# Final phase rework: four-deep buffering of the expert-row loads, the pair sum moved to the Pool engine, stores queued after all loads, and a new scratch tile for the last RMS norm

A Trainium2 kernel in raw Bass, reviewed for correctness before it was run.

## The reference

~~~python
import jax, jax.numpy as jnp
from jax import lax
import numpy as np
D_MODEL = 1024
BATCH = 1
SEQ = 128
DEPTH = 1
DEC_BATCH = 1
DEC_SEQ = 512
PAST_LEN = 128
GRID_W = 64
N_HEADS = 8
QK_NOPE = 64
QK_ROPE = 32
V_HEAD = 64
Q_LORA = 256
KV_LORA = 128
ROPE_AXIS = QK_ROPE // 2
ROPE_BASE = 10000.0
ATTN_SCALE = (QK_NOPE + QK_ROPE) ** -0.5
Q_BLOCK = 128
D_CONV = D_MODEL
CONV_W = 3
N_GROUPS = 4
EXP_PER_GROUP = 8
N_EXPERTS = N_GROUPS * EXP_PER_GROUP
TOP_K = 2
D_EXPERT = 256
EPS = 1e-6
IN_COLS = 3 * D_CONV + Q_LORA + KV_LORA + QK_ROPE + 2 * D_MODEL
kernel_name = "hybrid_dit_conv_mla_hmoe_step"
def rmsnorm(x, g):
    xf = x.astype(jnp.float32)
    r = lax.rsqrt(jnp.mean(xf * xf, axis=-1, keepdims=True) + EPS)
    return (xf * r).astype(x.dtype) * g
def axial_rope_tables(n_tokens):
    rows = n_tokens // GRID_W
    row = jnp.repeat(jnp.arange(rows), GRID_W).astype(jnp.float32)
    col = jnp.tile(jnp.arange(GRID_W), rows).astype(jnp.float32)
    inv = 1.0 / (ROPE_BASE ** (jnp.arange(0, ROPE_AXIS, 2, dtype=jnp.float32) / ROPE_AXIS))
    ang = jnp.stack([row[:, None] * inv, col[:, None] * inv], axis=1)
    return jnp.cos(ang), jnp.sin(ang)
def apply_axial_rope(x, cos, sin):
    shp = x.shape
    half = ROPE_AXIS // 2
    xr = x.reshape(shp[:-1] + (2, 2, half))
    x1, x2 = xr[..., 0, :], xr[..., 1, :]
    bshape = (shp[1],) + (1,) * (x.ndim - 3) + (2, half)
    cs = cos.reshape(bshape).astype(x.dtype)
    sn = sin.reshape(bshape).astype(x.dtype)
    out = jnp.stack([x1 * cs - x2 * sn, x2 * cs + x1 * sn], axis=-2)
    return out.reshape(shp)
def attend(q_nope, q_rope, k_nope, k_rope, v):
    b, n = q_nope.shape[0], q_nope.shape[1]
    nb = n // Q_BLOCK
    qn = jnp.moveaxis(q_nope.reshape(b, nb, Q_BLOCK, N_HEADS, QK_NOPE), 1, 0)
    qr = jnp.moveaxis(q_rope.reshape(b, nb, Q_BLOCK, N_HEADS, QK_ROPE), 1, 0)
    def block(args):
        qn_b, qr_b = args
        s = (jnp.einsum('bqhd,bkhd->bhqk', qn_b, k_nope)
             + jnp.einsum('bqhr,bkr->bhqk', qr_b, k_rope)) * ATTN_SCALE
        p = jax.nn.softmax(s.astype(jnp.float32), axis=-1).astype(v.dtype)
        return jnp.einsum('bhqk,bkhd->bqhd', p, v)
    o = lax.map(block, (qn, qr))
    return jnp.moveaxis(o, 0, 1).reshape(b, n, N_HEADS * V_HEAD)
def mixer(h, lw, rope, ctx_ckv, ctx_krope):
    b, n, _ = h.shape
    proj = h @ lw['w_in']
    sizes = [D_CONV, D_CONV, D_CONV, Q_LORA, KV_LORA, QK_ROPE, D_MODEL, D_MODEL]
    idx = [int(s) for s in np.cumsum(sizes)[:-1]]
    bg, cg, u_in, cq_raw, ckv_raw, kr, g_conv, g_mla = jnp.split(proj, idx, axis=-1)
    u = jnp.pad(cg * u_in, ((0, 0), (1, 1), (0, 0)))
    w = lw['conv_w']
    conv = u[:, :-2] * w[0] + u[:, 1:-1] * w[1] + u[:, 2:] * w[2]
    y_conv = (bg * conv) @ lw['w_conv_out']
    q = (rmsnorm(cq_raw, lw['q_norm']) @ lw['w_uq']).reshape(b, n, N_HEADS, QK_NOPE + QK_ROPE)
    q_nope, q_rope = q[..., :QK_NOPE], q[..., QK_NOPE:]
    ckv = rmsnorm(ckv_raw, lw['kv_norm'])
    if rope is not None:
        q_rope = apply_axial_rope(q_rope, rope[0], rope[1])
        kr = apply_axial_rope(kr, rope[0], rope[1])
    if ctx_ckv is not None:
        ckv_all = jnp.concatenate([ckv, ctx_ckv.astype(ckv.dtype)], axis=1)
        kr_all = jnp.concatenate([kr, ctx_krope.astype(kr.dtype)], axis=1)
    else:
        ckv_all, kr_all = ckv, kr
    m = ckv_all.shape[1]
    kv = (ckv_all @ lw['w_ukv']).reshape(b, m, N_HEADS, QK_NOPE + V_HEAD)
    k_nope, v_h = kv[..., :QK_NOPE], kv[..., QK_NOPE:]
    y_mla = attend(q_nope, q_rope, k_nope, kr_all, v_h) @ lw['w_o']
    merged = jax.nn.sigmoid(g_conv) * y_conv + jax.nn.sigmoid(g_mla) * y_mla
    return merged @ lw['w_mix_out'], ckv, kr
def hier_moe(h, lw):
    shp = h.shape
    t = h.reshape(-1, D_MODEL)
    p_grp = jax.nn.softmax((t @ lw['w_grp']).astype(jnp.float32), axis=-1)
    p_g, g_idx = lax.top_k(p_grp, 1)
    e_logits = (t @ lw['w_exp']).astype(jnp.float32).reshape(-1, N_GROUPS, EXP_PER_GROUP)
    sel = jnp.take_along_axis(e_logits, g_idx[:, :, None], axis=1)[:, 0]
    p_e = jax.nn.softmax(sel, axis=-1)
    top_w, top_i = lax.top_k(p_e, TOP_K)
    top_w = p_g * top_w / jnp.sum(top_w, axis=-1, keepdims=True)
    glob = g_idx * EXP_PER_GROUP + top_i
    combine = jnp.sum(jax.nn.one_hot(glob, N_EXPERTS, dtype=jnp.float32) * top_w[..., None], axis=1)
    combine = combine.astype(h.dtype)
    a = jnp.einsum('td,edf->tef', t, lw['w_up'])
    g = jnp.einsum('td,edf->tef', t, lw['w_gate'])
    act = jax.nn.silu(g) * a * combine[:, :, None]
    out = jnp.einsum('tef,efd->td', act, lw['w_down'])
    return out.reshape(shp)
def block(x, cond, lw, rope, ctx_ckv, ctx_krope):
    mod = jax.nn.silu(cond) @ lw['w_ada'] + lw['b_ada']
    shift1, scale1, gate1, shift2, scale2, gate2 = jnp.split(mod, 6, axis=-1)
    h = rmsnorm(x, lw['norm1']) * (1 + scale1) + shift1
    y, ckv, kr = mixer(h, lw, rope, ctx_ckv, ctx_krope)
    x = x + gate1 * y
    h = rmsnorm(x, lw['norm2']) * (1 + scale2) + shift2
    x = x + gate2 * hier_moe(h, lw)
    return x, ckv, kr
def setup_inputs(seed: int = 0) -> dict:
    key = jax.random.key(seed)
    ks = jax.random.split(key, 32)
    f32 = jnp.float32
    def nrm(k, shape, scale):
        return jax.random.normal(k, shape, f32) * scale
    def gain(k, shape):
        return 1.0 + 0.05 * jax.random.normal(k, shape, f32)
    L = DEPTH
    return {
        'x_prompt': nrm(ks[0], (BATCH, SEQ, D_MODEL), 1.0),
        'x_sample': nrm(ks[1], (DEC_BATCH, DEC_SEQ, D_MODEL), 1.0),
        'cache_ckv': nrm(ks[2], (DEC_BATCH, DEPTH, PAST_LEN, KV_LORA), 1.0),
        'cache_krope': nrm(ks[3], (DEC_BATCH, DEPTH, PAST_LEN, QK_ROPE), 1.0),
        'c': nrm(ks[4], (DEC_BATCH, D_MODEL), 1.0),
        'c_ctx': nrm(ks[5], (D_MODEL,), 1.0),
        'norm1': gain(ks[6], (L, D_MODEL)),
        'w_ada': nrm(ks[7], (L, D_MODEL, 6 * D_MODEL), D_MODEL ** -0.5),
        'b_ada': nrm(ks[8], (L, 6 * D_MODEL), 0.02),
        'w_in': nrm(ks[9], (L, D_MODEL, IN_COLS), D_MODEL ** -0.5),
        'conv_w': nrm(ks[10], (L, CONV_W, D_CONV), CONV_W ** -0.5),
        'w_conv_out': nrm(ks[11], (L, D_CONV, D_MODEL), D_CONV ** -0.5),
        'q_norm': gain(ks[12], (L, Q_LORA)),
        'w_uq': nrm(ks[13], (L, Q_LORA, N_HEADS * (QK_NOPE + QK_ROPE)), Q_LORA ** -0.5),
        'kv_norm': gain(ks[14], (L, KV_LORA)),
        'w_ukv': nrm(ks[15], (L, KV_LORA, N_HEADS * (QK_NOPE + V_HEAD)), KV_LORA ** -0.5),
        'w_o': nrm(ks[16], (L, N_HEADS * V_HEAD, D_MODEL), (N_HEADS * V_HEAD) ** -0.5),
        'w_mix_out': nrm(ks[17], (L, D_MODEL, D_MODEL), D_MODEL ** -0.5),
        'norm2': gain(ks[18], (L, D_MODEL)),
        'w_grp': nrm(ks[19], (L, D_MODEL, N_GROUPS), D_MODEL ** -0.5),
        'w_exp': nrm(ks[20], (L, D_MODEL, N_EXPERTS), D_MODEL ** -0.5),
        'w_up': nrm(ks[21], (L, N_EXPERTS, D_MODEL, D_EXPERT), D_MODEL ** -0.5),
        'w_gate': nrm(ks[22], (L, N_EXPERTS, D_MODEL, D_EXPERT), D_MODEL ** -0.5),
        'w_down': nrm(ks[23], (L, N_EXPERTS, D_EXPERT, D_MODEL), D_EXPERT ** -0.5),
        'final_norm': gain(ks[24], (D_MODEL,)),
    }
def reference(x_prompt, x_sample, cache_ckv, cache_krope, c, c_ctx, norm1, w_ada, b_ada,
              w_in, conv_w, w_conv_out, q_norm, w_uq, kv_norm, w_ukv, w_o, w_mix_out,
              norm2, w_grp, w_exp, w_up, w_gate, w_down, final_norm):
    rope = axial_rope_tables(x_sample.shape[1])
    xp, xs = x_prompt, x_sample
    ckv_states, krope_states = [], []
    for l in range(DEPTH):
        lw = {
            'norm1': norm1[l], 'w_ada': w_ada[l], 'b_ada': b_ada[l], 'w_in': w_in[l],
            'conv_w': conv_w[l], 'w_conv_out': w_conv_out[l], 'q_norm': q_norm[l],
            'w_uq': w_uq[l], 'kv_norm': kv_norm[l], 'w_ukv': w_ukv[l], 'w_o': w_o[l],
            'w_mix_out': w_mix_out[l], 'norm2': norm2[l], 'w_grp': w_grp[l],
            'w_exp': w_exp[l], 'w_up': w_up[l], 'w_gate': w_gate[l], 'w_down': w_down[l],
        }
        xp, ckv_p, kr_p = block(xp, c_ctx, lw, None, None, None)
        ckv_states.append(ckv_p)
        krope_states.append(kr_p)
        xs, _, _ = block(xs, c[:, None, :], lw, rope, cache_ckv[:, l], cache_krope[:, l])
    y_prompt = rmsnorm(xp, final_norm)
    y_sample = rmsnorm(xs, final_norm)
    new_ckv = jnp.stack(ckv_states, axis=1)
    new_krope = jnp.stack(krope_states, axis=1)
    return (y_prompt, y_sample, new_ckv, new_krope)
_drawn_inputs = setup_inputs
def setup_inputs(seed=0):
    import zlib
    import numpy as np
    out = dict(_drawn_inputs(seed))
    spreads = {}
    factors = {'cache_ckv': 3.464, 'cache_krope': 5.759, 'q_norm': 8.0}
    for name, (base, spread) in spreads.items():
        noise = np.random.default_rng([zlib.crc32(name.encode()), seed]).standard_normal(out[name].shape)
        drawn = base * np.exp(spread * noise) if base else spread * noise
        out[name] = __import__('jax').numpy.asarray(drawn.astype(out[name].dtype))
    for name, factor in factors.items():
        out[name] = (out[name] * factor).astype(out[name].dtype)
    return out
~~~

## The kernel before

This version passed the check below.

Parts that the change does not touch are left out, as marked.

~~~python
from contextlib import ExitStack
import numpy as np
import concourse.bass as bass
from concourse import mybir
ALU = mybir.AluOpType
ACT = mybir.ActivationFunctionType
AXX = mybir.AxisListType.X
F32 = mybir.dt.float32
F32R = mybir.dt.float32r
BF16 = mybir.dt.bfloat16
U32 = mybir.dt.uint32
I32 = mybir.dt.int32
P = 128
D = 1024
KD = D // P
N_SAMPLE, N_PROMPT, N_PAST = 512, 128, 128
T = N_SAMPLE + N_PROMPT
NT = T // P
NTS = N_SAMPLE // P
HALF = T // 2
NH, NOPE, ROPE, VH = 8, 64, 32, 64
QK = NOPE + ROPE
QL, KVL = 256, 128
LAT = QL + KVL + ROPE
KEYS = N_SAMPLE + N_PAST
NKT = KEYS // P
ALLK = KEYS + N_PROMPT
SCALE = float(QK) ** -0.5
GRID_W = 64
NG, EPG = 4, 8
NE = NG * EPG
DE = 256
EPS = 1e-6
PIECE = 2048
C_BG, C_CG, C_U, C_LAT = 0, D, 2 * D, 3 * D
C_GC = C_LAT + LAT
C_GM = C_GC + D
FAR = 1 << 16
BIG = 1e30
X_MAX = 2 * ((2 * T // P - 1 + 1) // 2)
TILES = NE + X_MAX + 2
K_ID, K_TRI, K_ONE = 0, 128, 256
K_SEL = 384
K_COS, K_SIN = 640, 704
K_IOTA = 768
K_SLOT = K_IOTA + TILES
K_REV = K_SLOT + P
K_VAL = K_REV + NE
K_MULT = K_VAL + 4 * NT
K_EVEN = K_MULT + NT - 1
K_N = K_EVEN + X_MAX // 2
def constants():
# ... lines 53 to 62 left out
    for k, f in ((K_COS, np.cos), (K_SIN, np.sin)):
        c[:, k:k + 64] = f(ang).reshape(NTS, P, 16).transpose(1, 0, 2).reshape(P, 64)
    c[:, K_IOTA:K_IOTA + TILES] = np.arange(TILES)
    c[:, K_SLOT:K_SLOT + P] = np.arange(P)
# ... lines 67 to 73 left out
def build(nc, io):
    es = ExitStack()
    def sem(name):
        return es.enter_context(nc.semaphore(name))
    placed = []
    def sb(name, shape, dt=F32, scope=None):
        placed.append(int(np.prod(shape[1:])) * (2 if dt == BF16 else 4))
        return (scope or es).enter_context(nc.sbuf_tensor(name, shape, dt))
    H2D = nc.dram_tensor("h2_rows", [T, D], F32, kind="Internal").ap()
    YD = nc.dram_tensor("expert_rows", [2 * T, D], F32, kind="Internal").ap()
    MODD = nc.dram_tensor("mod_parts", [4, 6 * D], F32, kind="Internal").ap()
    MODS = nc.dram_tensor("mod_rows", [2, 4 * D], F32, kind="Internal").ap()
# ... lines 86 to 89 left out
    gain1 = sb("gain1", [P, KD, 2])
    stat = sb("stat", [P, 96])
    cond4 = sb("cond4", [P, KD, 4], F32R)
    stg = [sb(f"stg{i}", [4, 256]) for i in range(2)]
# ... lines 94 to 108 left out
    RINGS = 8 * PIECE * 4 + 2 * KD * T * 4
# ... lines 110 to 131 left out
    V = sb("V", [P, NKT + 1, NH * VH], scope=part2)
# ... lines 133 to 158 left out
    xgT = [[sb(f"xgT{i}{h}", [P, KD, P], F32R) for h in range(2)] for i in range(2)]
    yo = [sb(f"yo{i}", [P, D]) for i in range(2)]
    actT = [sb(f"actT{h}", [P, 2, P], F32R) for h in range(2)]
    sa = [sb(f"sa{i}", [P, DE]) for i in range(2)]
    act_v = [sb(f"act_v{i}", [P, DE]) for i in range(2)]
    behind_p6 = sb("behind_p6", [P, 512])
    lg36 = sb("lg36", [NG + NE, T])
    lg = sb("lg", [P, NT, NG + NE])
    hot = sb("hot", [P, 2, NT, NE])
    tile_hot = sb("tile_hot", [P, 2 * NT, TILES])
    mask = sb("mask", [P, NT, NE], BF16)
    r_t = sb("r_t", [P, 2, NT, NE])
    r_gs, r_ge, r_gh = (sb(f"r_g{i}", [P, NT, NG]) for i in range(3))
    r5 = [sb(f"r5_{i}", [P, NT]) for i in range(8)]
    r10 = [sb(f"r10_{i}", [P, 2, NT]) for i in range(6)]
    r_k = sb("r_k", [P, NE, NT - 1])
    r_x = [sb(f"r_x{i}", [P, NE]) for i in range(4)]
    r_e = sb("r_e", [P, X_MAX])
    val = sb("val", [P, 2, NT, 3])
    wh = [sb(f"wh{i}", [P, PIECE], F32R) for i in range(3)]
    wl = [sb(f"wl{i}", [P, PIECE], F32R) for i in range(3)]
    gate2 = sb("gate2", [P, 2, D])
    assert sum(placed) >= RINGS
    x1 = sb("x1", [P, NT, D])
    gate1 = sb("gate1", [P, 2, D])
    sq2 = sb("sq2", [P, D])
    p7 = ExitStack()
    wr = [[sb(f"wraw{k}{i}", [P, PIECE], scope=p7) for i in range(2)] for k in range(2)]
    early = ExitStack()
    h2T = sb("h2T", [P, KD, T], scope=early)
    early.close()
    wr += [[sb(f"wraw2{i}", [P, PIECE], scope=p7) for i in range(2)]]
    p7.close()
    p8 = ExitStack()
    ya = [sb(f"ya{i}", [P, 2, D], scope=p8) for i in range(2)]
    yt = [sb(f"yt{i}", [P, D], scope=p8) for i in range(2)]
    fn_b = sb("fn_b", [P, D], scope=p8)
    p8.close()
    pair = [es.enter_context(nc.psum_tensor(f"pair{i}", [P, 1024], F32)) for i in range(4)]
    bank = [pair[i // 2][:, i % 2 * 512:(i % 2 + 1) * 512] for i in range(8)]
    s_cst, s_vec, s_bc, s_cache, s_mod1, s_n2, s_fn = (sem(n) for n in (
        "cst_in", "vec_in", "norms_in", "cache_in", "mod1_in", "norm2_in", "fnorm_in"))
    s_parts, s_msum, s_mods, s_g1, s_sh2, s_g2 = (sem(n) for n in (
        "mod_parts_in", "mod_sum", "mod_rows_w", "gate1_in", "shift2_in", "gate2_in"))
    x_in = [sem(f"x_in{i}") for i in range(NT)]
    x_again = [sem(f"x_again{i}") for i in range(NT)]
    raw_in = [sem(f"raw_in{i}") for i in range(4)]
    hi_done, lo_done, piece_used = sem("hi_done"), sem("lo_done"), sem("piece_used")
    dchain, achain = sem("dve_chain"), sem("act_chain")
    s_ukv_v = sem("w_ukv_v_in")
    s_vT, c_vT, s_cond2, s_cond = sem("vT_ps"), sem("vT_sb"), sem("cond2"), sem("cond4_rdy")
    stg_ready = sem("stg_ready")
    mod_w = [sem(f"mod_w{i}") for i in range(2)]
    s_rms0, s_xn, s_xT, s_xTe = sem("rms0"), sem("xn"), sem("xT_ps"), sem("xT_sb")
    s_m1T, s_aff, s_hhi, s_hlo = sem("mod1T_ps"), sem("h_affine"), sem("h_hi"), sem("h_lo")
    s_lat, s_rmsl, s_latn, s_lT, s_lTh, s_lTe = (sem(n) for n in (
        "lat_ps", "rms_lat", "lat_norm", "latT_ps", "latT_hi", "latT_sb"))
    s_kr = sem("k_rope_sb")
    s_q, s_qr, s_tq, s_tqe, s_kv, s_kve = (sem(n) for n in (
        "q_ps", "q_roped", "qT_ps", "qT_sb", "kv_ps", "kv_sb"))
    s_sc, s_mx, s_ex, s_pn, s_tp, s_pe, s_pv, s_oh, s_ol = (sem(n) for n in (
        "scores", "neg_max", "exps", "probs", "pT_ps", "pT_sb", "pv", "o_hi", "o_lo"))
    blk_done, blk_free, mod_c = sem("conv_done"), sem("conv_free"), sem("mod_c")
    gate_done, gate_free, y_done, y_free = sem("gate_done"), sem("gate_free"), sem("y_done"), sem("y_free")
    s_mhi, s_mlo, s_mlo2 = sem("merged_hi"), sem("merged_lo"), sem("merged_lo_last")
    s_mix, s_mixe = sem("mix_ps"), sem("mix_sb")
    s_rms2, s_h2T, s_h2Te = sem("rms2"), sem("h2T_ps"), sem("h2T_sb")
    s_h2g, s_h2 = sem("h2_scaled"), sem("h2_tok")
    h2_w = [sem(f"h2_w{i}") for i in range(2)]
    s_wr, s_lg, s_lgT = sem("router_w_in"), sem("logits_ps"), sem("logitsT_ps")
    s_lge, s_lgTe = sem("logits_sb"), sem("logitsT_sb")
    s_gx, s_dx, s_mask, s_pos = sem("grp_exp"), sem("top2_exp"), sem("mask_rdy"), sem("pos_ps")
    s_tri, s_hots, s_lists, s_rdy = sem("tri_rdy"), sem("hots_rdy"), sem("lists_ps"), sem("lists_rdy")
    s_extra, s_gx_in, s_dx_in = (sem(n) for n in ("extra_rdy", "grp_shift", "top2_diff"))
    s_atg, s_ats = sem("at_g_rdy"), sem("at_s_rdy")
    s_latw = sem("lat_w")
    turns = {nc.sync: sem("sp_turns"), nc.gpsimd: sem("pool_turns"), nc.scalar: sem("act_turns")}
    w_done = [[sem(f"moe_{what}_{k}") for k in "abc"] for what in ("hi", "lo", "used")]
    wr_in = [[sem(f"moe_raw_{k}{i}") for i in range(2)] for k in "abc"]
    s_tr, s_xgh, s_xgl, s_si, s_act, s_at, s_aT, s_aTh, s_ya, s_yd, s_xg0 = (sem(n) for n in (
        "xgT_ps", "xgT_hi", "xgT_lo", "silu_up", "act_rdy", "actT_ps", "actT_sb", "actT_hi", "y_lower", "y_upper", "xg_zeroed"))
    gat, sct = ([sem(f"{n}{i}") for i in range(2)] for n in ("gathered", "scattered"))
    ya_in = [sem(f"ya_in{i}") for i in range(2)]
    y_out = [sem(f"y_out{i}") for i in range(2)]
    s_x2, s_sq3, s_rms3, s_yt = sem("x2_rdy"), sem("sq3"), sem("rms3"), sem("yt_rdy")
    def v3(t, k, c):
        return t[:, 0:k * c].rearrange("p (k c) -> p k c", k=k)
    def halves(p):
        return [bank[2 * p + h][:, 0:HALF] for h in range(2)]
    def both(p):
        return pair[p][:, :].rearrange("p (h c) -> p h c", h=2)[:, :, 0:HALF]
    w_in = io["w_in"][0]
    ID5 = cst[0:5, K_SEL:K_SEL + 2 * P]
    RQ, RKV, R2, R3 = 8, 16, 40, 56
    kcol = [0, 128, 256, 384, 640, 512]
    stream = [0, 0, 0, 0, 1]
    spans = [(0, N_SAMPLE, 0), (N_SAMPLE, T, 1)]
    POOL_LO = 5
    N_ADA1 = 8
    N_LAT, N_UQ, N_UKV, N_ATT, N_CONV, N_G, N_M, N_MIX = 8, 10, 11, 12, 24, 40, 48, 56
    units = [(h, i) for h in range(NH) for i in range(NT)]
    ada_first = [N_ATT + h + min(h, 4) for h in range(NH)]
    ada_second = [N_ATT + 2 * h + 1 for h in range(4)]
    def nth(j0, d):
        return j0 + (d + 1)
    def nth_dma(j0, d, each=16):
        return j0 * (each // 2) + (each // 2 * (d - d % 2) + each)
    A, B, C = range(3)
    def wait_alone(eng, sem_, value):
        eng.wait_ge(sem_, value)
        eng.sem_inc(turns[eng])
    def extra_of(eng):
        eng.wait_ge(s_extra, 1)
        return eng.value_load(extra_i[0:1, 0:1], min_val=0, max_val=X_MAX)
    def sp_moe(sp):
        def expert(ap, e, rows):
            return ap[0][bass.ds(e, 1), rows, :].rearrange("a (k p) c -> p (a k) c", p=P)
# ... lines 276 to 293 left out
            sp.dma_start(v3(wr[C][d % 2], 2, D), expert(io["w_down"], e, slice(0, DE))).then_inc(wr_in[C][d % 2], 16)
        for j in range(2):
            load_up(A, 0, j)
            load_up(B, 0, j)
        sp.wait_ge(lo_done, N_MIX + 4)
        sp.dma_start(norm2_b[:, :], io["norm2"].partition_broadcast(P)).then_inc(s_n2, 16)
        for st in range(2):
            sp.dma_start(gain2[:, st, :], mod_row(st, 2)).then_inc(s_n2, 16)
        for st in range(2):
            sp.dma_start(shift2[:, st, :], mod_row(st, 1)).then_inc(s_sh2, 16)
        sp.dma_start(wrt[:, :, 0:NG], io["w_grp"][0].rearrange("(k p) c -> p k c", p=P)).then_inc(s_wr, 16)
        sp.dma_start(wrt[:, :, NG:], io["w_exp"][0].rearrange("(k p) c -> p k c", p=P)).then_inc(s_wr, 16)
        for i in range(NT):
            sp.wait_ge(s_h2, i + 1)
            sp.dma_start(H2D[i * P:(i + 1) * P, :], h2s[i % 2][:, :]).then_inc(h2_w[i % 2], 16)
        sp.wait_ge(s_lg, 2)
        load_down(0, 0)
        load_up(A, 0, 2)
        for st in range(2):
            sp.dma_start(gate2[:, st, :], mod_row(st, 3)).then_inc(s_g2, 16)
        X = extra_of(sp)
        with sp.Fori(2, X + NE, 2) as j0:
            for d in range(2):
                load_up(B, j0, d)
                load_down(j0, d - 1)
                load_up(A, j0, d + 1)
        load_down(X, NE - 1)
        wait_alone(sp, w_done[1][B], X + NE)
        wait_alone(sp, w_done[1][C], X + NE)
        wait_alone(sp, w_done[1][A], X + (NE + 1))
        sp.dma_start(fn_b[:, :], io["final_norm"].partition_broadcast(P)).then_inc(s_fn, 16)
        for p in range(2):
            sp.wait_ge(sct[p], X * 8 + NE * 8)
        for i in range(NT):
            if i >= 2:
                sp.wait_ge(s_x2, i - 1)
            sp.dma_start(ya[i % 2][:, :, :].rearrange("p a c -> p (a c)"),
                         YD[2 * i * P:2 * (i + 1) * P, :].rearrange("(p a) c -> p (a c)", a=2)
                         ).then_inc(ya_in[i % 2], 16)
            if i >= 1:
                store(sp, i - 1)
        store(sp, NT - 1)
        sp.wait_ge(y_out[0], 16 * 3)
        sp.wait_ge(y_out[1], 16 * 2)
        sp.wait_ge(s_latw, 32)
    def store(sp, i):
        sp.wait_ge(s_yt, i + 1)
        dst = io["y_sample"][0, i * P:(i + 1) * P, :] if i < NTS else io["y_prompt"][0]
        sp.dma_start(dst, yt[i % 2][:, :]).then_inc(y_out[i % 2], 16)
    def pool_moe(pool):
        pool.wait_ge(s_sh2, 32)
        for i in range(NT):
            pool.wait_ge(s_h2g, i + 1)
            pool.tensor_add(h2s[i % 2][:, :], h2s[i % 2][:, :], shift2[:, stream[i], :]).then_inc(s_h2, 1)
        def index(t, which, s_at, j0, d):
            pool.tensor_copy(t[d % 2][:, :], lists[:, which, bass.ds(j0 + d, 1)]).then_inc(s_at, 1)
            wait_alone(pool, s_at, nth(j0, d))
        def gather(j0, d):
            p = d % 2
            index(at_g, 0, s_atg, j0, d)
            pool.indirect_dma_start(
                out=xg[p][:, :], out_offset=None, in_=H2D,
                in_offset=bass.IndirectOffsetOnAxis(ap=at_g[p][:, :], axis=0),
                bounds_check=T - 1, oob_is_err=False).then_inc(gat[p], 16)
        def lo_down(j0, d):
            pool.wait_ge(w_done[0][C], nth(j0, d))
            pool.tensor_sub(wl[C][:, :], wr[C][d % 2][:, :], wh[C][:, :].bitcast(F32)).then_inc(w_done[1][C], 1)
        def scatter(j0, d):
            p = d % 2
            index(at_s, 1, s_ats, j0, d)
            pool.wait_ge(s_ya, nth(j0, d))
            wait_alone(pool, s_yd, nth(j0, d))
            pool.indirect_dma_start(
                out=YD, out_offset=bass.IndirectOffsetOnAxis(ap=at_s[p][:, :], axis=0),
                in_=yo[p][:, :], in_offset=None, bounds_check=2 * T - 1,
                oob_is_err=False).then_inc(sct[p], 16)
        def step(j0, d):
            first = isinstance(j0, int)
            if not (first and d < 1):
                pool.wait_ge(s_tr, nth(j0, d - 1))
                pool.wait_ge(gat[(d + 1) % 2], nth_dma(j0, d - 1))
            gather(j0, d + 1)
            if not (first and d < 2):
                if not (first and d < 4):
                    pool.wait_ge(sct[d % 2], nth_dma(j0, d - 4))
                scatter(j0, d - 2)
            if not (first and d < 2):
                lo_down(j0, d - 1)
        lo_down(0, 0)
        pool.wait_ge(s_rdy, 1)
        for i in range(2):
            pool.wait_ge(h2_w[i], 16 * (3 - i))
        pool.wait_ge(s_xg0, 2)
        gather(0, 0)
        for d in range(4):
            step(0, d)
        X = extra_of(pool)
        with pool.Fori(4, X + NE, 2) as j0:
            step(j0, 0)
            step(j0, 1)
        pool.wait_ge(sct[0], nth_dma(X, NE - 4))
        scatter(X, NE - 2)
        lo_down(X, NE - 1)
        pool.wait_ge(sct[1], nth_dma(X, NE - 3))
        scatter(X, NE - 1)
        pool.wait_ge(gat[0], nth_dma(X, NE))
        for p in range(2):
            pool.wait_ge(sct[p], X * 8 + NE * 8)
    def pe_turn2(pe, i):
        pe.wait_ge(s_h2, i + 1)
        if i >= 2:
            pe.wait_ge(s_h2Te, i - 1)
        for k in range(KD):
            x = pe.transpose(bank[2 + 2 * (i % 2) + k // 4][:, (k % 4) * P:(k % 4 + 1) * P],
                             h2s[i % 2][:, k * P:(k + 1) * P], ident)
        x.then_inc(s_h2T, 1)
    def pe_logits(pe, i):
        pe.wait_ge(s_wr, 32)
        pe.wait_ge(s_h2Te, i + 1)
        o = bank[6 + i // NTS][0:NG + NE, (i % NTS) * P:(i % NTS + 1) * P]
        for k in range(KD):
            x = pe.matmul(o, wrt[:, k, :], h2T[:, k, i * P:(i + 1) * P], start=(k == 0), stop=(k == KD - 1))
        if i >= NTS - 1:
            x.then_inc(s_lg, 1)
    def pe_moe(pe):
        def prod(out, st, mv, first, last):
            pe.matmul(out, st[0], mv[0], start=first, stop=False)
            pe.matmul(out, st[0], mv[1], start=False, stop=False)
            return pe.matmul(out, st[1], mv[0], start=False, stop=last)
        pe_logits(pe, 0)
        for i in range(3, NT):
            pe_turn2(pe, i)
            pe_logits(pe, i - 2)
        for i in range(NT - 2, NT):
            pe_logits(pe, i)
        for i in range(NT):
            pe.wait_ge(s_lge, 1 if i < NTS else 2)
            x = pe.transpose(bank[0][:, i * 36:i * 36 + 36], lg36[:, i * P:(i + 1) * P], ident[0:36, 0:36])
        x.then_inc(s_lgT, 1)
        pe.wait_ge(s_mask, 1)
        pe.wait_ge(s_tri, 3)
        for i in range(NT):
            for j in range(i):
# ... lines 437 to 498 left out
        X = extra_of(pe)
# ... lines 500 to 505 left out
    def act_moe(act, link):
        for i in range(NT):
            act.wait_ge(s_mixe, NT + i + 1)
            link(act.activation(sq2[:, :], x1[:, i, :], ACT.Square, accum_out=stat[:, R2 + i:R2 + i + 1]))
            act.activation(stat[:, R2 + 8 + i:R2 + 9 + i], stat[:, R2 + i:R2 + i + 1], ACT.Sqrt,
                           scale=1.0 / D, bias=stat[:, 95:96]).then_inc(s_rms2, 1)
            if i >= 2:
                h2T_out(act, i - 2)
# ... lines 514 to 539 left out
        def xg_hi(j0, d):
            act.wait_ge(s_tr, nth(j0, d))
            for b in range(2):
                x = act.copy(xgT[d % 2][0][:, 4 * b:4 * b + 4, :], v3(bank[b], 4, P))
            x.then_inc(s_xgh, 1)
        def y_half(j0, d):
            if not (isinstance(j0, int) and d < 2):
                act.wait_ge(sct[d % 2], nth_dma(j0, d - 2))
            wait_alone(act, w_done[2][C], nth(j0, d))
            act.activation(yo[d % 2][:, 0:512], bank[5][:, :], ACT.Copy,
                           scale=weights[:, bass.ds(j0 + d, 1)]).then_inc(s_ya, 1)
        def step(j0, d):
            first = isinstance(j0, int)
            if not (first and d < 1):
                silu(j0, d - 1)
            xg_hi(j0, d)
            if not (first and d < 1):
                hi_of(B, j0, d)
            if not (first and d < 2):
                y_half(j0, d - 2)
                hi_of(C, j0, d - 1)
            hi_of(A, j0, d + 1)
        step(0, 0)
        step(0, 1)
        X = extra_of(act)
        with act.Fori(2, X + NE, 2) as j0:
            step(j0, 0)
            step(j0, 1)
        silu(X, NE - 1)
        y_half(X, NE - 2)
        hi_of(C, X, NE - 1)
        y_half(X, NE - 1)
        for i in range(NT):
            act.wait_ge(s_x2, i + 1)
            if i >= 2:
                act.wait_ge(y_out[i % 2], 16 * (i // 2))
            link(act.activation(yt[i % 2][:, :], x1[:, i, :], ACT.Square, accum_out=stat[:, R3 + i:R3 + i + 1]))
            act.activation(stat[:, R3 + 8 + i:R3 + 9 + i], stat[:, R3 + i:R3 + i + 1], ACT.Sqrt,
                           scale=1.0 / D, bias=stat[:, 95:96]).then_inc(s_rms3, 1)
    def h2T_out(act, i):
        act.wait_ge(s_h2T, i + 1)
        for b in range(2):
            x = act.copy(h2T[:, 4 * b:4 * b + 4, i * P:(i + 1) * P], v3(bank[2 + 2 * (i % 2) + b], 4, P))
        x.then_inc(s_h2Te, 1)
    def dve_moe(dve, link):
        dve.wait_ge(s_h2g, NT)
        for i in range(2):
            dve.memset(xg[i][:, :], 0.0).then_inc(s_xg0, 1)
        dve.tensor_copy(val[:, :, :, 0:2], cst[:, K_VAL:K_VAL + 4 * NT].rearrange("p (c t v) -> p c t v", c=2, v=2))
        def lo_of(kind, j0, d):
            dve.wait_ge(w_done[0][kind], nth(j0, d))
            dve.tensor_sub(wl[kind][:, :], wr[kind][d % 2][:, :], wh[kind][:, :].bitcast(F32)
                           ).then_inc(w_done[1][kind], 1)
        lo_of(A, 0, 0)
        dve.wait_ge(s_lgT, 1)
        link(dve.tensor_copy(lg[:, :, :], v3(bank[0], NT, NG + NE)))
        def wide(ap, n):
            return ap.unsqueeze(2).to_broadcast([P, NT, n])
        def pick(src, top, hot_, n):
            rev = cst[:, K_REV + NE - n:K_REV + NE].unsqueeze(1).to_broadcast([P, NT, n])
            t = r_t[:, 0, :, 0:n]
            link(dve.tensor_reduce(top, src, AXX, ALU.max))
            link(dve.tensor_tensor(hot_, src, wide(top, n), ALU.is_equal))
            link(dve.tensor_mul(t, hot_, rev))
            link(dve.tensor_reduce(r5[7][:, :], t, AXX, ALU.max))
            link(dve.tensor_tensor(hot_, t, wide(r5[7][:, :], n), ALU.is_equal))
        gl, el = lg[:, :, 0:NG], lg[:, :, NG:]
        pick(gl, r5[0][:, :], r_gh[:, :, :], NG)
        dve.tensor_tensor(r_gs[:, :, :], gl, wide(r5[0][:, :], NG), ALU.subtract).then_inc(s_gx_in, 1)
        link(dve.tensor_scalar(r_gh[:, :, :], r_gh[:, :, :], BIG, -BIG, ALU.mult, ALU.add))
        link(dve.tensor_add(el.rearrange("p t (g e) -> p t g e", g=NG), el.rearrange("p t (g e) -> p t g e", g=NG),
# ... lines 611 to 701 left out
            dve.wait_ge(s_aTh, nth(j0, d))
            dve.tensor_sub(actT[1][:, :, :], v3(bank[4], 2, P), actT[0][:, :, :].bitcast(F32)).then_inc(s_aT, 1)
        def y_half(j0, d):
            dve.wait_ge(w_done[2][C], nth(j0, d))
            if not (isinstance(j0, int) and d < 2):
                dve.wait_ge(sct[d % 2], nth_dma(j0, d - 2))
            dve.tensor_scalar(yo[d % 2][:, 512:D], bank[6][:, :], weights[:, bass.ds(j0 + d, 1)], None,
                              ALU.mult).then_inc(s_yd, 1)
        def step(j0, d):
            first = isinstance(j0, int)
            if not (first and d < 1):
                gate_mul(j0, d - 1)
            xg_lo(j0, d)
            if not (first and d < 1):
                lo_of(B, j0, d)
            if not (first and d < 2):
                y_half(j0, d - 2)
            if not (first and d < 1):
                act_out(j0, d - 1)
            lo_of(A, j0, d + 1)
        step(0, 0)
        step(0, 1)
        X = extra_of(dve)
        with dve.Fori(2, X + NE, 2) as j0:
            step(j0, 0)
            step(j0, 1)
        gate_mul(X, NE - 1)
        y_half(X, NE - 2)
        act_out(X, NE - 1)
        y_half(X, NE - 1)
        dve.wait_ge(s_fn, 16)
        dve.wait_ge(s_g2, 32)
        for i in range(NT + 1):
            if i < NT:
                dve.wait_ge(ya_in[i % 2], 16 * (i // 2 + 1))
                t = ya[i % 2]
                link(dve.tensor_add(t[:, 0, :], t[:, 0, :], t[:, 1, :]))
                link(dve.tensor_mul(t[:, 0, :], t[:, 0, :], gate2[:, stream[i], :]))
                dve.tensor_add(x1[:, i, :], x1[:, i, :], t[:, 0, :]).then_inc(s_x2, 1)
            if i >= 1:
                n = i - 1
                dve.wait_ge(s_rms3, n + 1)
                link(dve.reciprocal(stat[:, 72 + n:73 + n], stat[:, R3 + 8 + n:R3 + 9 + n]))
                dve.scalar_tensor_tensor(out=yt[n % 2][:, :], in0=x1[:, n, :], scalar=stat[:, 72 + n:73 + n],
                                         in1=fn_b[:, :], op0=ALU.mult, op1=ALU.mult).then_inc(s_yt, 1)
    block = es.enter_context(nc.Block())
    @block.sync
    def _(sp):
        sp.dma_start(cst[:, :], io["consts"]).then_inc(s_cst, 16)
        sp.dma_start(vecs[0:8, :], io["c"][0].rearrange("(k p) -> k p", p=P)).then_inc(s_vec, 16)
        sp.dma_start(vecs[8:16, :], io["c_ctx"].rearrange("(k p) -> k p", p=P)).then_inc(s_vec, 16)
        sp.dma_start(vecs[16:24, :], io["norm1"][0].rearrange("(k p) -> k p", p=P)).then_inc(s_vec, 16)
        sp.dma_start(vecs[24:48, :], io["conv_w"][0].rearrange("w (k p) -> (w k) p", p=P)).then_inc(s_vec, 16)
        def x_rows(i):
            return io["x_sample"][0, i * P:(i + 1) * P, :] if i < NTS else io["x_prompt"][0]
        for i in range(NT):
            sp.dma_start(x_tok[:, i, :], x_rows(i)).then_inc(x_in[i], 16)
        def load(n, src, k, c, i=0, step=0):
            if n >= 4:
                wait_alone(sp, lo_done, i * step + (n - 3))
            sp.dma_start(v3(raw[n % 4], k, c), src).then_inc(raw_in[n % 4], 16)
        def kpc(ap):
            return ap.rearrange("(k p) c -> p k c", p=P)
        def ada(n, c):
            load(n, kpc(io["w_ada"][0][:, c * 256:(c + 1) * 256]), KD, 256)
        for c in range(N_ADA1):
            ada(c, c)
        for kh in range(2):
            load(N_LAT + kh, kpc(w_in[kh * 512:(kh + 1) * 512, C_LAT:C_LAT + LAT]), 4, LAT)
        sp.dma_start(qn_b[:, :], io["q_norm"].partition_broadcast(P)).then_inc(s_bc, 16)
        sp.dma_start(kvn_b[:, :], io["kv_norm"].partition_broadcast(P)).then_inc(s_bc, 16)
        load(N_UQ, kpc(io["w_uq"][0]), 2, NH * QK)
        sp.wait_ge(lo_done, N_UKV - 3)
        for e, s_in in enumerate((raw_in[N_UKV % 4], s_ukv_v)):
            sp.dma_start(v3(raw[N_UKV % 4][:, e * 512:], NH, 64),
                         io["w_ukv"][0].rearrange("p (h s c) -> s p h c", s=2, h=NH)[e]).then_inc(s_in, 16)
        sp.wait_ge(s_hlo, KD)
        sp.dma_start(lat[:, NT, QL:QL + KVL], io["cache_ckv"][0, 0]).then_inc(s_cache, 16)
# ... lines 780 to 804 left out
        for i in range(NT):
            sp.dma_start(x1[:, i, :], x_rows(i)).then_inc(x_again[i], 16)
        sp_moe(sp)
    @block.gpsimd
# ... lines 809 to 842 left out
    def _(pe):
# ... lines 844 to 964 left out
        def scores(n):
# ... lines 966 to 968 left out
            qh = qT[:, h, i * P:(i + 1) * P]
            if i < NTS:
                for c in range(2):
                    x = pe.matmul(bank[2 * (n % 2) + c][:, 0:HALF], qh, kT[:, h, c * HALF:(c + 1) * HALF],
# ... lines 973 to 976 left out
        def p_turn(n):
            h, i = units[n]
            pe.wait_ge(s_pn, n + 1)
            if n >= 1:
                pe.wait_ge(s_pe, n)
            for kt in range(NKT if i < NTS else 1):
                x = pe.transpose(bank[4 + kt // 4][:, (kt % 4) * P:(kt % 4 + 1) * P],
                                 prob[n % 2][:, kt * P:(kt + 1) * P], ident)
            x.then_inc(s_tp, 1)
        def pv_sample(h):
            pe.wait_ge(s_pe, h * NT + NTS)
            if h >= 1:
                pe.wait_ge(s_ol, 2 * h - 1)
# ... lines 990 to 1009 left out
        for n, (h, i) in enumerate(units):
# ... lines 1011 to 1013 left out
            if i == 2:
                ada_att(ada_first[h], h)
            if i == NTS:
                pv_sample(h)
                if h < 4:
# ... lines 1019 to 1090 left out
    def _(act):
# ... lines 1092 to 1104 left out
        for i in range(NT):
            act.wait_ge(x_in[i], 16)
            link(act.activation(sq0[:, :], x_tok[:, i, :], ACT.Square, accum_out=stat[:, i:i + 1]))
        act.wait_ge(s_tri, 3)
        act.activation(stat[:, 0:NT], stat[:, 0:NT], ACT.Sqrt, scale=1.0 / D, bias=stat[:, 95:96]).then_inc(s_rms0, 1)
        split_hi(0, PIECE)
        split_hi(1, PIECE)
# ... lines 1112 to 1125 left out
        for i in range(NT):
# ... lines 1127 to 1129 left out
            link(act.activation(qtok[0][:, 0:2, :].rearrange("p a b -> p (a b)")[:, 0:128], bank[i][:, 256:384],
                                ACT.Square, accum_out=stat[:, RKV + i:RKV + i + 1]))
            link(act.activation(qtok[0][:, 0:3, :].rearrange("p a b -> p (a b)")[:, 0:256], bank[i][:, 0:256],
                                ACT.Square, accum_out=stat[:, RQ + i:RQ + i + 1]))
        for r, n in ((RQ, QL), (RKV, KVL)):
            x = act.activation(stat[:, r:r + NT], stat[:, r:r + NT], ACT.Sqrt, scale=1.0 / n, bias=stat[:, 95:96])
        x.then_inc(s_rmsl, 1)
        act.wait_ge(s_ukv_v, 16)
# ... lines 1138 to 1166 left out
        def exps(n):
# ... lines 1168 to 1170 left out
            if n >= 2:
                act.wait_ge(s_tp, n - 1)
            if i < NTS:
                dst, src = prob[b][:, :].rearrange("p (h c) -> p h c", h=2), both(b)
            else:
                dst, src = prob[b][:, 0:P], bank[2 * b][:, 0:P]
            act.activation(dst, src, ACT.Exp, bias=stat[:, st:st + 1], scale=SCALE,
                           accum_out=stat[:, st + 1:st + 2]).then_inc(s_ex, 1)
        def o_hi(h, prompt):
            r = (h % 2) * 64
# ... lines 1181 to 1188 left out
        for n, (h, i) in enumerate(units):
            if n + 1 < len(units):
                exps(n + 1)
            act.wait_ge(s_tp, n + 1)
            if i < NTS:
                if i == 0 and h >= 1:
                    act.wait_ge(s_pv, 2 * h - 1)
# ... lines 1196 to 1202 left out
            if i == 1 and h < 4:
                split_hi(ada_second[h], PIECE)
            if i == NTS and h + 1 < NH:
                split_hi(ada_first[h + 1], PIECE)
        for prompt in range(2):
# ... lines 1208 to 1240 left out
    def _(dve):
# ... lines 1242 to 1251 left out
        def ada_out(n, c, b):
# ... lines 1253 to 1259 left out
            dve.tensor_copy(dst, b[0:4, :]).then_inc(stg_ready, 1)
        dve.memset(stat[:, 95:96], EPS).then_inc(s_tri, 1)
        dve.wait_ge(s_cst, 16)
        dve.tensor_copy(tri_b[:, :], cst[:, K_TRI:K_TRI + P]).then_inc(s_tri, 1)
# ... lines 1264 to 1270 left out
        dve.wait_ge(s_rms0, 1)
        link(dve.reciprocal(stat[:, 32:37], stat[:, 0:NT]))
        for i in range(NT):
            dve.tensor_scalar(x_tok[:, i, :], x_tok[:, i, :], stat[:, 32 + i:33 + i], None,
                              ALU.mult).then_inc(s_xn, 1)
        split_lo(0, PIECE)
# ... lines 1277 to 1309 left out
        dve.wait_ge(s_rmsl, 1)
        dve.reciprocal(stat[:, 32:37], stat[:, RQ:RQ + NT])
        link(dve.reciprocal(stat[:, 37:42], stat[:, RKV:RKV + NT]))
        for i in range(NT):
            b = bank[i]
            dve.scalar_tensor_tensor(out=lat[:, i, 0:QL], in0=b[:, 0:QL], scalar=stat[:, 32 + i:33 + i],
                                     in1=qn_b[:, :], op0=ALU.mult, op1=ALU.mult)
            dve.scalar_tensor_tensor(out=lat[:, i, QL:QL + KVL], in0=b[:, QL:QL + KVL],
                                     scalar=stat[:, 37 + i:38 + i], in1=kvn_b[:, :], op0=ALU.mult, op1=ALU.mult)
            if i < NTS:
                x = rope(halfview(lat[:, i:i + 1, QL + KVL:LAT], 1),
                         halfview(b[:, QL + KVL:LAT].unsqueeze(1), 1), i, 1)
# ... lines 1322 to 1334 left out
        for i in range(NT):
# ... lines 1336 to 1338 left out
            for c in range(2):
                src = v3(bank[2 * (i % 2) + c], 4, QK)
                dst = qtok[i % 2][:, 4 * c:4 * c + 4, :]
                if i < NTS:
                    dve.tensor_copy(dst[:, :, 0:NOPE], src[:, :, 0:NOPE])
                    x = rope(halfview(dst[:, :, NOPE:QK], 4), halfview(src[:, :, NOPE:QK], 4), i, 4)
# ... lines 1345 to 1348 left out
        def top(n):
            i, b = n % NT, n % 2
            dve.wait_ge(s_sc, n + 1)
            if i < NTS:
                link(dve.tensor_reduce(stat[:, 46 + b:47 + b], both(b), mybir.AxisListType.XY, ALU.max))
            else:
                link(dve.tensor_reduce(stat[:, 46 + b:47 + b], bank[2 * b][:, 0:P], AXX, ALU.max))
            dve.tensor_scalar(stat[:, 20 + 4 * b:21 + 4 * b], stat[:, 46 + b:47 + b], -SCALE, None,
                              ALU.mult).then_inc(s_mx, 1)
        def o_lo(h, prompt):
# ... lines 1359 to 1368 left out
        for n, (h, i) in enumerate(units):
            b, w = n % 2, KEYS if i < NTS else P
            dve.wait_ge(s_ex, n + 1)
            link(dve.reciprocal(stat[:, 48 + b:49 + b], stat[:, 21 + 4 * b:22 + 4 * b]))
            dve.tensor_scalar(prob[b][:, 0:w], prob[b][:, 0:w], stat[:, 48 + b:49 + b], None,
                              ALU.mult).then_inc(s_pn, 1)
            if n + 2 < len(units):
# ... lines 1376 to 1378 left out
            if i == 3:
                ada_out_att(ada_first[h])
            if i == NTS and h + 1 < NH:
                if h < 4:
                    dve.wait_ge(lo_done, ada_second[h] + 1)
# ... lines 1384 to 1393 left out
        LINKS_CONV = 10
# ... lines 1395 to 1404 left out
        with dve.Fori(0, 4) as it:
# ... lines 1406 to 1413 left out
            for mm in range(2):
# ... lines 1415 to 1421 left out
                W = T + 2
# ... lines 1423 to 1447 left out
        LINKS_GATE = 8
# ... lines 1449 to 1480 left out
        def add_y(c, i):
# ... lines 1482 to 1486 left out
            link(dve.tensor_mul(y, y, gate1[:, stream[i], cs]))
            dve.tensor_add(x1[:, i, cs], x1[:, i, cs], y).then_inc(s_mixe, 1)
        def scale_rows(i):
            dve.wait_ge(s_rms2, i + 1)
            link(dve.reciprocal(stat[:, 64 + i:65 + i], stat[:, R2 + 8 + i:R2 + 9 + i]))
            if i >= 2:
                dve.wait_ge(s_h2T, i - 1)
                dve.wait_ge(h2_w[i % 2], 16 * (i // 2))
            dve.scalar_tensor_tensor(out=h2s[i % 2][:, :], in0=x1[:, i, :], scalar=stat[:, 64 + i:65 + i],
                                     in1=gain2[:, stream[i], :], op0=ALU.mult, op1=ALU.mult).then_inc(s_h2g, 1)
        dve.wait_ge(s_g1, 32)
# ... lines 1498 to 1511 left out
INS = ["x_prompt", "x_sample", "cache_ckv", "cache_krope", "c", "c_ctx", "norm1", "w_ada", "b_ada", "w_in",
       "conv_w", "w_conv_out", "q_norm", "w_uq", "kv_norm", "w_ukv", "w_o", "w_mix_out", "norm2", "w_grp",
       "w_exp", "w_up", "w_gate", "w_down", "final_norm"]
OUTS = [("y_prompt", (1, N_PROMPT, D)), ("y_sample", (1, N_SAMPLE, D)),
        ("new_ckv", (1, 1, N_PROMPT, KVL)), ("new_krope", (1, 1, N_PROMPT, ROPE))]
def kernel(**inputs):
# ... lines 1518 to 1522 left out
    io = {name[3:]: nc.dram_tensor(name, a.shape, mybir.dt.from_np(a.dtype), kind="ExternalInput").ap()
          for name, a in arrays.items()}
    for name, shape in OUTS:
        io[name] = nc.dram_tensor(f"out_{name}", shape, F32, kind="ExternalOutput").ap()
# ... lines 1527 to 1530 left out
~~~

## The change

The change shortens the tail after the expert loop. Four `ya` buffers, each load with its own semaphore, let the first four loads of expert rows start at once, and the sum of the two expert rows moves from the Vector engine to the idle Pool engine. The Scalar engine's square for the last norm writes its discarded output to `sq2`, so it no longer waits for `yt` to be stored. The Vector engine, now the only writer of `yt`, takes that wait over.

~~~diff
--- before.py
+++ after.py
@@ -189,9 +189,9 @@
     early.close()
     wr += [[sb(f"wraw2{i}", [P, PIECE], scope=p7) for i in range(2)]]
     p7.close()
     p8 = ExitStack()
-    ya = [sb(f"ya{i}", [P, 2, D], scope=p8) for i in range(2)]
+    ya = [sb(f"ya{i}", [P, 2, D], scope=p8) for i in range(NTS)]
     yt = [sb(f"yt{i}", [P, D], scope=p8) for i in range(2)]
     fn_b = sb("fn_b", [P, D], scope=p8)
     p8.close()
     pair = [es.enter_context(nc.psum_tensor(f"pair{i}", [P, 1024], F32)) for i in range(4)]
@@ -237,9 +237,10 @@
     wr_in = [[sem(f"moe_raw_{k}{i}") for i in range(2)] for k in "abc"]
     s_tr, s_xgh, s_xgl, s_si, s_act, s_at, s_aT, s_aTh, s_ya, s_yd, s_xg0 = (sem(n) for n in (
         "xgT_ps", "xgT_hi", "xgT_lo", "silu_up", "act_rdy", "actT_ps", "actT_sb", "actT_hi", "y_lower", "y_upper", "xg_zeroed"))
     gat, sct = ([sem(f"{n}{i}") for i in range(2)] for n in ("gathered", "scattered"))
-    ya_in = [sem(f"ya_in{i}") for i in range(2)]
+    ya_in = [sem(f"ya_in{i}") for i in range(NT)]
+    s_ysum = sem("expert_rows_added")
     y_out = [sem(f"y_out{i}") for i in range(2)]
     s_x2, s_sq3, s_rms3, s_yt = sem("x2_rdy"), sem("sq3"), sem("rms3"), sem("yt_rdy")
     def v3(t, k, c):
         return t[:, 0:k * c].rearrange("p (k c) -> p k c", k=k)
@@ -324,16 +325,15 @@
         sp.dma_start(fn_b[:, :], io["final_norm"].partition_broadcast(P)).then_inc(s_fn, 16)
         for p in range(2):
             sp.wait_ge(sct[p], X * 8 + NE * 8)
         for i in range(NT):
-            if i >= 2:
-                sp.wait_ge(s_x2, i - 1)
-            sp.dma_start(ya[i % 2][:, :, :].rearrange("p a c -> p (a c)"),
+            if i >= NTS:
+                sp.wait_ge(s_x2, i - NTS + 1)
+            sp.dma_start(ya[i % NTS][:, :, :].rearrange("p a c -> p (a c)"),
                          YD[2 * i * P:2 * (i + 1) * P, :].rearrange("(p a) c -> p (a c)", a=2)
-                         ).then_inc(ya_in[i % 2], 16)
-            if i >= 1:
-                store(sp, i - 1)
-        store(sp, NT - 1)
+                         ).then_inc(ya_in[i], 16)
+        for i in range(NT):
+            store(sp, i)
         sp.wait_ge(y_out[0], 16 * 3)
         sp.wait_ge(y_out[1], 16 * 2)
         sp.wait_ge(s_latw, 32)
     def store(sp, i):
@@ -398,8 +398,12 @@
         scatter(X, NE - 1)
         pool.wait_ge(gat[0], nth_dma(X, NE))
         for p in range(2):
             pool.wait_ge(sct[p], X * 8 + NE * 8)
+        for i in range(NT):
+            pool.wait_ge(ya_in[i], 16)
+            t = ya[i % NTS]
+            pool.tensor_add(t[:, 0, :], t[:, 0, :], t[:, 1, :]).then_inc(s_ysum, 1)
     def pe_turn2(pe, i):
         pe.wait_ge(s_h2, i + 1)
         if i >= 2:
             pe.wait_ge(s_h2Te, i - 1)
@@ -570,11 +574,9 @@
         hi_of(C, X, NE - 1)
         y_half(X, NE - 1)
         for i in range(NT):
             act.wait_ge(s_x2, i + 1)
-            if i >= 2:
-                act.wait_ge(y_out[i % 2], 16 * (i // 2))
-            link(act.activation(yt[i % 2][:, :], x1[:, i, :], ACT.Square, accum_out=stat[:, R3 + i:R3 + i + 1]))
+            link(act.activation(sq2[:, :], x1[:, i, :], ACT.Square, accum_out=stat[:, R3 + i:R3 + i + 1]))
             act.activation(stat[:, R3 + 8 + i:R3 + 9 + i], stat[:, R3 + i:R3 + i + 1], ACT.Sqrt,
                            scale=1.0 / D, bias=stat[:, 95:96]).then_inc(s_rms3, 1)
     def h2T_out(act, i):
         act.wait_ge(s_h2T, i + 1)
@@ -732,17 +734,18 @@
         dve.wait_ge(s_fn, 16)
         dve.wait_ge(s_g2, 32)
         for i in range(NT + 1):
             if i < NT:
-                dve.wait_ge(ya_in[i % 2], 16 * (i // 2 + 1))
-                t = ya[i % 2]
-                link(dve.tensor_add(t[:, 0, :], t[:, 0, :], t[:, 1, :]))
+                dve.wait_ge(s_ysum, i + 1)
+                t = ya[i % NTS]
                 link(dve.tensor_mul(t[:, 0, :], t[:, 0, :], gate2[:, stream[i], :]))
                 dve.tensor_add(x1[:, i, :], x1[:, i, :], t[:, 0, :]).then_inc(s_x2, 1)
             if i >= 1:
                 n = i - 1
                 dve.wait_ge(s_rms3, n + 1)
                 link(dve.reciprocal(stat[:, 72 + n:73 + n], stat[:, R3 + 8 + n:R3 + 9 + n]))
+                if n >= 2:
+                    dve.wait_ge(y_out[n % 2], 16 * (n // 2))
                 dve.scalar_tensor_tensor(out=yt[n % 2][:, :], in0=x1[:, n, :], scalar=stat[:, 72 + n:73 + n],
                                          in1=fn_b[:, :], op0=ALU.mult, op1=ALU.mult).then_inc(s_yt, 1)
     block = es.enter_context(nc.Block())
     @block.sync
~~~

## The check

The check is the build for the chip, then a run in the instruction-level simulator with its race detector on. The run must end, and the outputs must be finite and agree with the reference within bounds. The ways it can end:

A. it passes
B. a data race: two accesses to the same memory (SBUF, PSUM or DRAM) that nothing orders, a PSUM bank conflict among them
C. a semaphore race: a wait that different increments can meet, or an increment or clear that is not ordered with a wait and can change what the wait sees
D. deadlock or hang: instructions wait on each other for ever, whether the build finds the cycle, the simulator stops, or the run times out
E. NaN or inf turns up in an output or on the way
F. wrong values: finite, but they differ from the reference by more than the check allows
G. a read of memory that was never written or still holds another tile's data, or an access out of bounds
H. the build refuses the kernel: no space, an operand or instruction that the hardware rules do not allow, or a check of the builder such as low-precision accumulation
I. the chip stops the program with an error

## The review, before the run

**Space and aliasing.** This is the riskiest part, because `p8` lies over the raw weight tiles.
- `p7` holds A0, A1, B0, B1, C0 and C1 at 8 KiB per partition each, 48 KiB in all. Its peak is 52 KiB while `h2T` (20 KiB) sits behind the first four.
- `p8` is now 4×8 + 2×4 + 4 = 44 KiB, so the high-water mark does not grow.
- By allocation order `ya0..3` cover A0, A1, B0 and B1. `yt0` and `yt1` cover C0, and `fn_b` covers the first half of C1.
- `yt` and `fn_b` have therefore moved from B to C, and `ya` now covers B as well as A.

**Old users of that memory.**
- Before its first `p8` DMA, SP waits for `w_done[1][B]` at X+NE, `w_done[1][C]` at X+NE and `w_done[1][A]` at X+NE+1.
- A has one more piece than the others because each step prepares `d + 1`, so these are the final counts.
- Each low-part subtraction waits for `w_done[0]`, so the Scalar reads of the raw tiles and the weight DMAs are covered as well.
- The first `yt` writer is now DVE. It has passed `dve.wait_ge(s_fn, 16)`, which follows SP's wait on C, so Pool's `lo_down` reads of C0 come earlier.
- `h2T` was finished before `load_down(0, 0)`, through `sp.wait_ge(s_lg, 2)`.

**`ya` trips.**
- Loads 0 to 3 go to distinct buffers after both `sct` waits, so `YD` is complete.
- Load 4 reuses `ya[0]` behind `sp.wait_ge(s_x2, i - NTS + 1)`, a wait for 1.
- That increment is on DVE's add into `x1` for trip 0, which follows the linked multiply. The multiply follows `s_ysum` ≥ 1, which is Pool's last read of `ya[0][:, 1, :]`. Every earlier access is ordered.
- Pool waits for `ya_in[i]` at 16, and each of these semaphores gets exactly one DMA. Pool's sum is in place on identical addresses, so it crosses no partitions.
- `s_ysum` has one writer, five increments in order, and waits of 1 to 5.

**`yt`.**
- For n = 2, 3, 4 DVE waits for `y_out[0]` ≥ 16, `y_out[1]` ≥ 16 and `y_out[0]` ≥ 32, which are stores 0, 1 and both 0 and 2.
- Store 2 cannot be issued until `s_yt` ≥ 3, after the wait it might otherwise have satisfied. Store 4 is held in the same way.
- SP's closing waits of 48 and 32 match three and two stores.
- A wait between `link(reciprocal)` and the scaling instruction already appears in `scale_rows`.

**Deadlock.**
- All loads now precede all stores on SP, so a store might be needed before load 4 is issued.
- Load 4 needs only `s_x2` = 1, which DVE trip 0 gives without any store.
- DVE first needs a store in trip 3 (n = 2, store 0). By then SP has passed load 4, and `s_yt` ≥ 1 came from trip 1.
- Trip 4 needs `s_ysum` = 5 and store 1. Trip 5 needs store 2, whose `s_yt` ≥ 3 came in trip 3. No cycle exists.

**Scalar scratch.** `sq2` is allocated before `p7` and not inside it, so `p8` does not touch it. Successive squares on ACT are ordered by `link`, as in the first loop of `act_moe`. ACT still waits for `s_x2` before reading `x1`, and DVE waits for `s_rms3` before using the root.

**Hardware rules and numerics.** Pool touches only SBUF here; the Trainium skill (GPSIMD Engine Reference) forbids it PSUM alone. The sum stays fp32 with the same operands, so the values should not move beyond rounding. No PSUM bank or index changes.

**Semaphores.** The declared count rises by four, from 149 to 153, under the 256 that the Trainium skill's architecture page gives. Any amount reserved by the builder is not visible.

**Least trusted place.** The shifted overlay, `yt` and `fn_b` on C and `ya[2]`, `ya[3]` on B, is covered by the three `w_done[1]` waits. They hold. The second is the semaphore budget.

A 0.90, B 0.03, C 0.01, D 0.02, E 0.005, F 0.01, G 0.005, H 0.015, I 0.005

Forecast: A

## The result

The version passed the check.

## Which parts matter

Each of these was run through the same check:

- the change without its part at lines 328 to 335 (from `if i >= 2:`) of the kernel before: deadlocked ("DeadlockException: Deadlock detected! / simulate(): machine quiescent with 24 timeline(s) still parked — deadlock: /   core 0 I-4667: parked on DeviceAcquire { device: Engine { engine: Activation, component: WAIT_STAGE }, role: OTHER, parts: DeviceParts { mask: 65535, mode: 0 } }")
- the change without its part at lines 574 to 576 (from `if i >= 2:`) of the kernel before: passed the check

## Why

The version passes because each shared tile in the tail has one chain of waits from writer to reader, and the changed parts use the same semaphore indices and counts.

**Load semaphores.** SP's new loop ends each load with `).then_inc(ya_in[i], 16)`, and Pool answers with `pool.wait_ge(ya_in[i], 16)`. Each of the five semaphores gets one DMA, so 16 can only mean that this load has landed.

The run with the SP part (lines 328 to 335) left out decides how tightly the two are tied. The old SP code raises only `ya_in[0]` and `ya_in[1]`, through `ya_in[i % 2]`. Counted out:
- Pool does sums 0 and 1, then waits in trip 2 for `ya_in[2]`, which no line raises. `s_ysum` stays at 2.
- DVE opens trip 2 with `dve.wait_ge(s_ysum, i + 1)`, a wait for 3. Only later in that trip would it scale n = 1 and bring `s_yt` to 2.
- SP issues load 2 first, then calls `store(sp, i - 1)`, which waits for `s_yt` ≥ 2. That increment lies behind DVE's blocked wait.
- ACT in trip 2 waits for `s_x2` ≥ 3 and has 2.

The tool reports a deadlock and names a parked Activation instruction, which fits ACT's place. It does not name the semaphore, so the chain above comes from the code.

**Reuse of `ya[0]`.** Load 4 is the only load into a used buffer. It waits on `sp.wait_ge(s_x2, i - NTS + 1)`, a wait for 1. DVE's add into `x1` gives that count after the linked multiply, which itself follows Pool's sum. So all readers of `ya[0]` are done. Without this wait, load 4 could overwrite rows that Pool or DVE still reads; not run.

**Reuse of `yt`.** DVE now waits with `dve.wait_ge(y_out[n % 2], 16 * (n // 2))`: 16, 16 and 32 for n = 2, 3, 4. Store n cannot start before `s_yt` ≥ n + 1, so a later store cannot fill an earlier count. If the wait had been dropped from ACT and not added to DVE, nothing would order DVE's write against the store two rows earlier; not run.

The second run restores the old ACT part, with its `y_out` wait and its square into `yt`, and it passes. The chain `s_x2`, ACT square, `s_rms3`, DVE write, `s_yt`, store still orders every use of `yt`, and ACT waits for the store itself. So `sq2` is not needed for correctness. It takes ACT's square off `yt` and frees it from the stores.

**Loads before stores.** Load 4 needs only `s_x2` = 1, which DVE's trip 0 gives with no store done. DVE first needs a store in trip 3, store 0, and `s_yt` ≥ 1 came in trip 1. Even a wait for `s_x2` = 4 at load 4 would have closed no cycle: DVE's trip 3 raises `s_x2` to 4 before its `y_out` wait, but a demand for 5 could never be met, because trip 4 needs load 4. Not run.

**Overlay.** The four `ya` tiles take the place of the A and B raw tiles; `yt` and `fn_b` lie over C. SP passes the three `wait_alone(sp, w_done[1][...], ...)` lines before its first load there, and DVE passes `s_fn` before its first write of `yt`. Space falls short nowhere: 44 KiB per partition against 48 KiB.

**Not settled.** No run removes the overlay waits or DVE's `y_out` wait, and none removes the load 4 wait by itself. No timing is shown, so whether the tail became shorter is open.

## On a chip

No run on a chip is shown, and the simulator pass says nothing of the time gained there. The Trainium skill (SBUF — State Buffer) states that a Vector instruction with two SBUF inputs and a GpSimd instruction that reads SBUF exclude each other, so Pool's sums may hold up the DVE multiplies and adds, or be held up by them. That bears on speed, not on the order the semaphores fix.

## The review in hindsight

The forecast was right. The deciding step was the trip-by-trip account of the tail: "Load 4 needs only `s_x2` = 1, which DVE trip 0 gives without any store", together with "Pool waits for `ya_in[i]` at 16, and each of these semaphores gets exactly one DMA". The first shows that putting all loads ahead of all stores closes no cycle. The second is the pairing whose loss hung the machine in the run with SP's part left out.

The overlay arithmetic also holds: 44 KiB in `p8` lies within the 48 KiB of raw tiles, and `yt` and `fn_b` do move onto C. The semaphore count of 153 was no obstacle to the build.

One sentence is looser than its conclusion. "By then SP has passed load 4" is not forced when DVE reaches trip 3, since SP may lag; what matters is that nothing load 4 waits for is missing by then. The conclusion stands. The review rightly treated ACT's `sq2` square as safe, and the second run adds that the old form was safe too.

## What to carry to other kernels

When a change turns one semaphore per buffer into one per transfer, check that producer and consumer use the same index and count; the run that kept the producer's old `i % 2` indexing hung. When loads are queued ahead of all stores on one queue, count which trip first needs a store and which count the last load waits for. A part of a change that can be left out with the check still passing was not needed for that check; its reason may lie in overlap, but trace the remaining waits before calling it unneeded for correctness.
